# A change to a kernel

A Trainium2 kernel in raw Bass for eight cores. Each change is traced through the code before it is run; then its result is given, and at the end why.

## The inputs

From the reference program:

~~~python
D_MODEL = 1024
BATCH = 8
SEQ = 2048
DEPTH = 2
GRID_W = 64
CTX_LEN = 256
N_HEADS = 8
HEAD_DIM = 64
ATTN_W = N_HEADS * HEAD_DIM
CONV_W = 512
CONV_K = 3
NA_ROWS = 8
NA_COLS = 16
D_FF = 2816
N_EXPERTS = 8
TOP_K = 2
N_DENSE = (DEPTH + 1) // 2
N_MOE = DEPTH // 2
PROJ_W = 3 * ATTN_W + 3 * CONV_W
EPS = 1e-6
NEG_INF = -1e30
kernel_name = "hybrid_natten_shortconv_moe_dit_block"
def setup_inputs(seed: int = 0) -> dict:
    key = jax.random.key(seed)
    ks = jax.random.split(key, 26)
    f32 = jnp.float32
    D = D_MODEL
    def nrm(k, shape, scale):
        return jax.random.normal(k, shape, f32) * scale
    return {
        "x": nrm(ks[0], (BATCH, SEQ, D), 1.0),
        "c": nrm(ks[1], (BATCH, D), 1.0),
        "ctx": nrm(ks[2], (BATCH, CTX_LEN, D), 1.0),
        "c_ctx": nrm(ks[3], (D,), 1.0),
        "w_ada": nrm(ks[4], (DEPTH, D, 6 * D), 0.5 * D ** -0.5),
        "b_ada": nrm(ks[5], (DEPTH, 6 * D), 0.02),
        "norm_mix": 1.0 + nrm(ks[6], (DEPTH, D), 0.02),
        "norm_ffn": 1.0 + nrm(ks[7], (DEPTH, D), 0.02),
        "w_in": nrm(ks[8], (DEPTH, D, PROJ_W), D ** -0.5),
        "w_conv": nrm(ks[9], (DEPTH, CONV_K, CONV_W), CONV_K ** -0.5),
        "rpb": nrm(ks[10], (DEPTH, N_HEADS, 2 * NA_ROWS - 1, 2 * NA_COLS - 1), 0.2),
        "w_attn_out": nrm(ks[11], (DEPTH, ATTN_W, D), ATTN_W ** -0.5),
        "w_conv_out": nrm(ks[12], (DEPTH, CONV_W, D), CONV_W ** -0.5),
        "w_gate": nrm(ks[13], (DEPTH, D, 2 * D), D ** -0.5),
        "b_gate": nrm(ks[14], (DEPTH, 2 * D), 0.02),
        "w_out": nrm(ks[15], (DEPTH, D, D), D ** -0.5),
        "w_ffn_gate": nrm(ks[16], (N_DENSE, D, D_FF), D ** -0.5),
        "w_ffn_up": nrm(ks[17], (N_DENSE, D, D_FF), D ** -0.5),
        "w_ffn_down": nrm(ks[18], (N_DENSE, D_FF, D), D_FF ** -0.5),
        "w_router": nrm(ks[19], (N_MOE, D, N_EXPERTS), D ** -0.5),
        "w_exp_gate": nrm(ks[20], (N_MOE, N_EXPERTS, D, D_FF), D ** -0.5),
        "w_exp_up": nrm(ks[21], (N_MOE, N_EXPERTS, D, D_FF), D ** -0.5),
        "w_exp_down": nrm(ks[22], (N_MOE, N_EXPERTS, D_FF, D), D_FF ** -0.5),
        "norm_final": 1.0 + nrm(ks[23], (D,), 0.02),
    }
~~~

## The kernel

This version passes the check below. Parts that the changes do not touch are left out, as marked.

~~~python
from contextlib import ExitStack
import numpy as np
import concourse.bass as bass
import concourse.mybir as mybir
from concourse.bass_utils import run_bass_kernel_spmd
F32 = mybir.dt.float32
BF16 = mybir.dt.bfloat16
I32 = mybir.dt.int32
AF = mybir.ActivationFunctionType
ALU = mybir.AluOpType
AX = mybir.AxisListType
D = 1024
S_LAT = 2048
L_CTX = 256
T_ALL = S_LAT + L_CTX
DFF = 2816
NE = 8
NV = 304
TILES = [(0, 512), (512, 512), (1024, 512), (1536, 512), (2048, 256)]
GROUPS = [(0, 4), (4, 4), (8, 4), (12, 4), (16, 3), (19, 3)]
NEG = -1e30
BT = 128
NB = 39
NSA, NSB = 15, 3
# ... lines 25 to 28 left out
for _n, _w in (("wdesc", 8), ("thr", 16), ("bio", NB), ("sio", NS), ("pio", 1), ("seg", 128), ("iq", 128), ("tk", 32), ("ust", 128)):
    RC[_n] = (_o, _w)
    _o += _w
NRC = _o
# ... lines 33 to 38 stand in the diff
        self.name = name
        self.w = None
        self.r = []
class Chan:
# ... lines 43 to 46 left out
class Eng:
# ... lines 48 to 60 left out
    def sync_for(self, reads, writes, own=False):
        for b in reads:
            if b.w is not None:
                ch, cnt = b.w
                if ch is self.chan and self.is_pe:
                    continue
                self._wait(ch, cnt)
        for b in writes:
            if b.w is not None:
                ch, cnt = b.w
                if ch is not self.chan:
                    self._wait(ch, cnt)
            for ch, cnt in b.r:
                if ch is not self.chan or own:
                    self._wait(ch, cnt)
# ... lines 76 to 87 left out
    def op(self, fn, reads=(), writes=(), own=False):
        self.sync_for(reads, writes, own)
        ins = fn(self.eng)
        ins.then_inc(self.chan.sem, 1)
        self.chan.count += 1
        self._mark((self.chan, self.chan.count), reads, writes)
        return ins
# ... lines 95 to 98 left out
    def gather(self, chan, out, in_, idx, rows, reads=(), writes=()):
# ... lines 100 to 106 left out
    def scatter_add(self, chan, out, in_, idx, rows, reads=(), writes=()):
# ... lines 108 to 118 left out
    def dma(self, chan, out, in_, reads=(), writes=()):
        self.sync_for(reads, writes)
        ins = self.eng.dma_start(out=out, in_=in_)
        ins.then_inc(chan.sem, 16)
        chan.count += 16
        self._mark((chan, chan.count), reads, writes)
        return ins
# ... lines 126 to 134 left out
        self.sp = Eng(self, "sp", nc.sync)
# ... lines 136 to 149 left out
        self.lo = 16512
# ... lines 151 to 177 left out
        for _ in range(n):
# ... lines 179 to 189 left out
class Ring:
# ... lines 191 to 207 left out
    def get(self, j, ahead=None):
        upto = min(len(self.jobs), j + (self.n if ahead is None else ahead))
        while self.emitted < upto:
            i = self.emitted
            s = i % self.n
            for (off, a, b, src) in self.jobs[i]:
                dst = self.t[s][:, off:off + b] if a == 0 else self.view(s, off, a, b)
                self.q.dma(self.c[s], dst, src, writes=[self.b[s]])
# ... lines 216 to 218 left out
def build():
    nc = bass.Bass("TRN2", target_bir_lowering=False)
    def din(name, shape):
        return nc.dram_tensor(name, shape, F32, kind="ExternalInput").ap()
    xT_d = din("xT", [D, S_LAT])
# ... lines 224 to 231 stand in the diff
    wmix_d = din("wmix", [2, 19, 128, 3072])
    wffn_d = din("wffn", [8, 3, 128, 3072])
    wea_d = din("wea", [NE * NSA * 128, 4096])
    web_d = din("web", [NE * NSB * 128, 2048])
    rc_d = din("rc", [128, NRC])
    out_d = nc.dram_tensor("out", [S_LAT, D], F32, kind="ExternalOutput").ap()
    wa_d = nc.dram_tensor("wa16", [NE * NSA * 128, 4096], BF16).ap()
    wb_d = nc.dram_tensor("wb16", [NE * NSB * 128, 2048], BF16).ap()
    hs_d = nc.dram_tensor("hs", [S_LAT, D], BF16).ap()
    xk_d = nc.dram_tensor("xtok", [S_LAT + 128, D], F32).ap()
    with ExitStack() as ctx:
        fw = FW(nc, ctx)
        pe, act, dve, pool, sp = fw.pe, fw.act, fw.dve, fw.pool, fw.sp
        def sbt(stack, name, shape, dt):
            return fw.arena.take(stack, "s_" + name, shape, dt)
        def sbh(stack, name, shape, dt):
            return fw.arena.take(stack, "s_" + name, shape, dt, hi=True)
        xT = sbh(ctx, "xT", [128, 8, T_ALL], F32)
# ... lines 250 to 252 left out
        def hv(k, ti):
            t0, N = TILES[ti]
# ... lines 255 to 260 left out
        identb = sbt(ctx, "identb", [128, 128], BF16)
# ... lines 262 to 274 left out
        b_vecs, b_mod, b_amod, b_cond = Buf("vecs"), Buf("mod"), Buf("amod"), Buf("cond")
        b_const = Buf("const")
        b_idn = Buf("idn")
# ... lines 278 to 281 left out
        psbig = ctx.enter_context(nc.psum_tensor("psbig", [128, 3072], F32))
        banks = [psbig[:, i * 512:(i + 1) * 512] for i in range(6)]
        bbank = [Buf(f"pb{i}") for i in range(6)]
        ptb = [ctx.enter_context(nc.psum_tensor(f"ptb{i}", [128, 1024], BF16)) for i in range(2)]
        bptb = [Buf(f"ptb{i}") for i in range(2)]
        bank_i = [0]
        nb_mod = [5]
# ... lines 289 to 326 left out
        b_vecs.w = (ch_misc, ch_misc.count)
        b_idn.w = (ch_idb, ch_idb.count)
# ... lines 329 to 331 left out
        def load_xt(t):
            t0, N = TILES[t]
# ... lines 334 to 340 left out
        def mod_finish(l, pm, bpm, m0, m1, n):
            o0 = l * 96 + m0 * 2
            w_ = (m1 - m0) * 2
            dve.op(lambda e: e.tensor_tensor(out=modsb[:, o0:o0 + w_], in0=pm[:, m0 * 2:m1 * 2], in1=vecs[:, 16 + o0:16 + o0 + w_], op=ALU.add),
                   reads=[bpm, b_vecs], writes=[b_modl[l]])
            idx = 1 if n == 0 else 4
            no = (208 if n == 0 else 224) + l * 8
            for w in range(2):
                dve.op(lambda e: e.scalar_tensor_tensor(out=am4[:, l, n, :, w], in0=mod4[:, l, idx, :, w], scalar=1.0,
                                                        in1=vecs[:, no:no + 8], op0=ALU.add, op1=ALU.mult),
                       reads=[b_modl[l], b_vecs], writes=[b_amodl[l]])
# ... lines 352 to 358 stand in the diff
                slab = ring1.view(s, 0, 8, 128)
                o = m * 2
                for k in range(8):
                    pe.op(lambda e: e.matmul(pm[:, o:o + 2], lhsT=slab[:, k, :], rhs=condS[:, 2 * k:2 * k + 2],
                                             start=(k == 0), stop=(k == 7)),
                          reads=[bs, b_cond], writes=[bpm])
                if i == 31:
                    mod_finish(0, pm, bpm, 16, 48, 1)
# ... lines 367 to 522 left out
        for l in range(2):
# ... lines 524 to 530 left out
            if not last:
                mix_jobs(ring, l, tl_q)
                with ExitStack() as ps:
# ... lines 534 to 540 left out
                    sp._wait(wr0.c[1], 16)
                    load_xt(2)
                    sp._wait(wr0.c[3], 16)
# ... lines 544 to 546 left out
                    pm, bpm = banks[4], bbank[4]
                    for m in range(16):
                        s, bs = wr0.get(m // 4)
# ... lines 550 to 555 left out
                    mod_finish(0, pm, bpm, 0, 16, 0)
                    for e_ in (act, dve, pool, sp):
                        e_._wait(pe.chan, pe.chan.count)
            with ExitStack() as mix:
                fw.arena.take(mix, f"s_mixpad{l}x", [128, 6144], BF16)
                halves = [[t for t in tl_q if t < 2], [t for t in tl_q if t >= 2]]
                wo_groups = WO_GROUPS
                yaT = sbt(mix, f"yaT{l}", [128, 4, S_LAT if last else T_ALL], BF16)
                bya = [Buf(f"ya{j}") for j in range(4)]
# ... lines 565 to 716 stand in the diff
                            if hp == 0:
                                gn.to(9 * (ti + 2))
                            if ti in tl_q:
                                p_, bp_ = nb()
# ... lines 721 to 735 stand in the diff
                            nc4 = N // 128
                            for c in range(nc4):
                                for k in range(8):
# ... lines 739 to 760 stand in the diff
                    fw.barrier()
                with ExitStack() as cm:
                    ycT = sbt(cm, f"ycT{l}", [128, 4, S_LAT if last else T_ALL], BF16)
                    byc = [[Buf(f"yc{j}_{t}") for t in range(5)] for j in range(4)]
                    nb_mod[0] = 6
                    with ExitStack() as cv:
                        z = sbt(cv, f"z{l}", [128, S_LAT if last else T_ALL], F32)
# ... lines 768 to 790 stand in the diff
                            cast(1 if last else 2)
                            w_bg, w_cg, w_u = ring.view(s, 0, 8, 128), ring.view(s, 1024, 8, 128), ring.view(s, 2048, 8, 128)
                            for ti in tl_q:
                                t0, N = TILES[ti]
                                pss = []
                                for wv in (w_bg, w_cg, w_u):
                                    p_, bp_ = nb()
                                    for k in range(8):
                                        pe.op(lambda e: e.matmul(p_[:, :N], lhsT=wv[:, k, :], rhs=hv(k, ti),
                                                                 start=(k == 0), stop=(k == 7)),
                                              reads=[bs, bh[k][ti]], writes=[bp_])
                                    pss.append((p_, bp_))
                                act.op(lambda e: e.activation(out=bgs[:, t0:t0 + N], in_=pss[0][0][:, :N], func=AF.Copy),
                                       reads=[pss[0][1]], writes=[bbgs[ti]])
                                cc = t1[ci % 2]
                                bcc = bt1[ci % 2]
# ... lines 807 to 818 stand in the diff
                        jb = 8
                        g5 = None
                        for hi, hf in enumerate(halves):
                            if hi == 1:
                                nb_mod[0] = 5
                                bank_i[0] = 0
                                g5 = tok_norm(range(12), L) if last else norm_mod(l, 1, halves[0])
                                if last:
                                    woE = sbt(mg, "woE", [128, 2048], BF16)
# ... lines 828 to 831 left out
                            for m in range(8):
                                s, bs = ring.get(jb)
# ... lines 834 to 838 left out
                                for ti in hf:
                                    t0, N = TILES[ti]
                                    for half, (w_g, w_y, ysrc, bysrc) in enumerate(((w_g1, w_a, yaT, bya), (w_g2, w_c, ycT, byc))):
# ... lines 842 to 849 left out
                                        act.op(lambda e: e.activation(out=t1[half][:, :N], in_=pg[:, :N], func=AF.Sigmoid,
                                                                      bias=vcol(248 + l * 16 + half * 8 + m), scale=1.0),
# ... lines 852 to 999 left out
        nb_mod[0] = 5
        bank_i[0] = 0
# ... lines 1002 to 1013 left out
        qb = [scr[:, 704 + i * 32:704 + (i + 1) * 32] for i in range(4)]
# ... lines 1015 to 1019 left out
        def vop(fn, reads=(), writes=None):
# ... lines 1021 to 1161 left out
        def stage_gu(s):
            b, q = divmod(s, 6)
            N = 512 if q < 5 else 256
# ... lines 1165 to 1178 left out
        def stage_t(s):
            b, q = divmod(s, 6)
            m = 4 if q < 5 else 2
            x = s % 2
            n = tp[0] % 2
            tp[0] += 1
            for i in range(m):
                pe.op(lambda e: e.transpose(out=ptb[n][:, i * 128:(i + 1) * 128], in_=actb[x][:, i * 128:(i + 1) * 128], identity=identb[:]),
                      reads=[b_ab[x], b_idn], writes=[bptb[n]])
            act.op(lambda e: e.activation(out=act_t[x][:, 0:m * 128], in_=ptb[n][:, 0:m * 128], func=AF.Copy), reads=[bptb[n]], writes=[b_at[x]])
        def stage_d(s):
            b, q = divmod(s, 6)
            m = 4 if q < 5 else 2
            x = s % 2
            j = slabs(q)[2]
            for h in range(2):
                for i in range(m):
                    pe.op(lambda e: e.matmul(accs[h][:, :], lhsT=act_t[x][:, i * 128:(i + 1) * 128], rhs=W[j][:, i * 1024 + h * 512:i * 1024 + (h + 1) * 512],
                                             start=(q == 0 and i == 0), stop=(q == 5 and i == m - 1)),
                          reads=[b_at[x], bW[j]], writes=[b_acc[h]])
                if q == 5:
                    dve.op(lambda e: e.scalar_tensor_tensor(out=yst[b % 2][:, h * 512:(h + 1) * 512], in0=accs[h][:, :], scalar=L["wsl"][:, b:b + 1],
                                                            in1=g2b[:, h * 512:(h + 1) * 512], op0=ALU.mult, op1=ALU.mult),
                           reads=[b_acc[h], L["babc"], L["bwsl"]], writes=[b_ys[b % 2]])
# ... lines 1203 to 1240 left out
        for c in range(16):
            i4, i2 = c % 4, c % 2
# ... lines 1243 to 1251 left out
            sp.dma(ch_out[i4], out_d[c * 128:(c + 1) * 128, :], ob[i4][:], reads=[b_ob[i4]])
        for c in ch_out:
            sp._wait(c, c.count)
        fw.barrier()
    return nc
def _fm(v):
    v = np.asarray(v, np.float32)
    return np.ascontiguousarray(v.reshape(-1, 128).T)
def _prep_shared(inp):
# ... lines 1261 to 1279 stand in the diff
    wa = wa.reshape(2, 8, 128, 12, 512).transpose(0, 3, 2, 1, 4)
    sh["wada"] = np.ascontiguousarray(wa.reshape(2, 12, 128, 4096)[0, 0:4])
    wam = f(inp["w_ada"]).reshape(2, 8, 128, 48, 128).transpose(0, 3, 2, 1, 4).reshape(2, 48, 128, 1024)
    sh["wadaM"] = np.ascontiguousarray(np.concatenate([wam[0, 16:], wam[1]], axis=0))
    rc = np.zeros((128, NRC), np.float32)
    def put(n, v):
        o, w = RC[n]
        rc[:, o:o + w] = np.broadcast_to(v, (128, w))
    put("ust", np.triu(np.ones((128, 128), np.float32), 1))
# ... lines 1289 to 1293 left out
    put("tk", np.tile(np.arange(16), 2)[None] * 128.0 + np.arange(128)[:, None] + 1.0)
    put("pio", np.arange(128)[:, None])
    put("seg", np.tile((np.arange(16) > 0), 8)[None])
# ... lines 1297 to 1303 left out
        for hp in range(4):
# ... lines 1305 to 1313 left out
        for gi, (m0, cnt) in enumerate(WO_GROUPS):
# ... lines 1315 to 1318 left out
        for gi, (j0, G) in enumerate(GR):
# ... lines 1320 to 1341 left out
def _prep_vecs(inp, b):
    v = np.zeros((128, NV), np.float32)
    c = _fm(inp["c"][b])
    cc = _fm(inp["c_ctx"])
    v[:, 0:16] = np.stack([c, cc], axis=2).reshape(128, 16)
    for l in range(2):
        ba = _fm(inp["b_ada"][l])
        v[:, 16 + l * 96:16 + (l + 1) * 96] = np.stack([ba, ba], axis=2).reshape(128, 96)
        v[:, 208 + l * 8:216 + l * 8] = _fm(inp["norm_mix"][l])
        v[:, 224 + l * 8:232 + l * 8] = _fm(inp["norm_ffn"][l])
        v[:, 248 + l * 16:264 + l * 16] = _fm(inp["b_gate"][l])
        wc = np.asarray(inp["w_conv"][l], np.float32)
        for tap in range(3):
# ... lines 1355 to 1360 stand in the diff
    cx = np.asarray(inp["ctx"], np.float32)
# ... lines 1362 to 1368 stand in the diff
    return maps
def kernel(**inputs):
    nc = build()
# ... lines 1372 to 1375 stand in the diff
~~~

## The check

Each version is built for the chip and then run in the instruction-level simulator with its race detector on. The run must end, and the outputs must be finite and agree with the reference within bounds. A version can fail by a data race, a semaphore race, a deadlock, NaN or inf, wrong values, a read of memory that it has not written, or a refusal by the build. The simulator fills memory that was never written with NaN and refuses most reads of bytes that still belong to an earlier tile.

## Change 1, to the kernel above

~~~diff
--- before.py
+++ after.py
@@ -33,6 +33,11 @@
 NRCS = NRC - 128
 GR = [(0, 3), (3, 3), (6, 3), (9, 3), (12, 3), (15, 3), (18, 2), (20, 2)]
 WO_GROUPS = [(0, 2), (2, 3), (5, 3)]
+COLK = [(0, 2)] + [(c - 1, 3) for c in range(1, 7)] + [(6, 2)]
+BOFF = {("L", 0): (0, 2, 192), ("I", 0): (384, 3, 192), ("R", 0): (960, 2, 192),
+        ("L", 1): (1344, 2, 128), ("I", 1): (1600, 3, 128), ("R", 1): (1984, 2, 128)}
+NBI = 2240
+RTG = [(0, 2), (1, 1), (1, 2), (0, 3)]
 class Buf:
     __slots__ = ("name", "w", "r")
     def __init__(self, name=""):
@@ -224,8 +229,8 @@
     ctxT_d = din("ctxT", [D, L_CTX])
     vecs_d = din("vecs", [128, NV])
     ident_d = din("ident", [128, 128])
-    mask_d = din("mask", [128, 15 * 64])
-    bias_d = din("biasT", [2, 128, 4 * 15 * 64])
+    mask_d = din("mask", [128, NBI])
+    bias_d = din("biasT", [2, 4, 128, NBI])
     wr_d = din("wr", [128, 64])
     wada_d = din("wada", [4, 128, 4096])
     wada1_d = din("wadaM", [80, 128, 1024])
@@ -352,7 +357,7 @@
         r1off = fw.arena.lo
         sbt(ctx, "xstg1", [128, 1024], F32)
         def mod1_gen(ring1):
-            pm, bpm = banks[5], bbank[5]
+            pm, bpm = banks[4][:, 384:480], Buf("pmod")
             for i in range(80):
                 l, m = (0, 16 + i) if i < 32 else (1, i - 32)
                 s, bs = ring1.get(i)
@@ -565,152 +570,171 @@
                 with ExitStack() as at:
                     qT = sbt(at, f"qT{l}", [128, T_ALL], BF16)
                     kT = sbt(at, f"kT{l}", [128, T_ALL], BF16)
-                    Vt = sbt(at, f"Vt{l}", [128, 18, 128], BF16)
-                    biasf = sbt(at, f"biasf{l}", [128, 960], F32)
-                    biasb = sbt(at, f"biasb{l}", [128, 960], BF16)
-                    maskt = sbt(at, f"mask{l}", [128, 64], F32)
-                    Pb = [sbt(at, f"Pb{l}_{i}", [128, 832], BF16) for i in range(3)]
-                    PTs = [sbt(at, f"PTs{l}_{i}", [128, 7 * 128], BF16) for i in range(2)]
+                    Vt = sbt(at, f"Vt{l}", [128, 34, 130], BF16)
+                    biasb = sbt(at, f"biasb{l}", [128, NBI], BF16)
+                    maskt = sbt(at, f"mask{l}", [128, NBI], BF16)
+                    Pb = [sbt(at, f"Pb{l}_{i}", [128, 640], BF16) for i in range(3)]
+                    PTs = [sbt(at, f"PTs{l}_{i}", [128, 640], BF16) for i in range(2)]
+                    Ob = [sbt(at, f"Ob{l}_{i}", [128, 128], BF16) for i in range(2)]
+                    bmk = sbt(at, f"bmk{l}", [128, 128], BF16)
+                    ist = sbt(at, f"ist{l}", [128, 64], BF16)
                     nmx = [sbt(at, f"nmx{l}_{i}", [128, 1], F32) for i in range(3)]
-                    rsum = [sbt(at, f"rsum{l}_{i}", [128, 1], F32) for i in range(3)]
-                    rinv = [sbt(at, f"rinv{l}_{i}", [128, 1], F32) for i in range(3)]
+                    rinv = [sbt(at, f"rinv{l}_{i}", [128, 1], F32) for i in range(2)]
                     bq = [Buf(f"q{t}") for t in range(5)]
                     bk = [Buf(f"k{t}") for t in range(5)]
-                    bV = [Buf(f"V{t}") for t in range(5)]
-                    bbiasf, bbiasb = Buf("biasf"), Buf("biasb")
-                    bmask = Buf("mask")
+                    bV = [Buf(f"V{t}") for t in range(3)]
+                    bbiasb, bmask, bbmk = Buf("biasb"), Buf("mask"), Buf("bmk")
                     bPb = [Buf(f"Pb{i}") for i in range(3)]
                     bPTs = [Buf("PTs0"), Buf("PTs1")]
-                    bst = [Buf(f"st{i}") for i in range(3)]
-                    bO = [Buf("O0"), Buf("O1")]
+                    bnm = [Buf(f"nm{i}") for i in range(3)]
+                    bri, bOb, bO = [[Buf(f"{n}{i}") for i in range(2)] for n in ("ri", "Ob", "O")]
+                    bOT = [Buf("OT0"), Buf("OT1")]
                     ch_b = fw.chan(f"c_bias{l}")
                     ch_m = fw.chan(f"c_mask{l}")
-                    sp.dma(ch_m, maskt[:], mask_d[:, 0:64], writes=[bmask])
-                    for i in range(3):
-                        dve.op(lambda e: e.memset(Pb[i][:, 0:64], 0.0), writes=[bPb[i]])
+                    pool.dma(ch_m, maskt[:], mask_d, writes=[bmask])
+                    dve.op(lambda e: e.memset(Vt[:, :, 128:130], 1.0), writes=bV)
+                    dve.op(lambda e: e.memset(bmk[:], 0.0), writes=[bbmk])
+                    for i in range(2):
+                        dve.op(lambda e: e.memset(bmk[i * 64:(i + 1) * 64, i * 64:(i + 1) * 64], 1.0), reads=[bbmk], writes=[bbmk])
+                    dve.op(lambda e: e.tensor_tensor(out=ist[:], in0=identb[:, 0:64], in1=identb[:, 64:128], op=ALU.add),
+                           reads=[b_idn], writes=[bbmk])
+                    kL = kT[:, 0:S_LAT].rearrange("p (c s x) -> p c s x", c=8, s=4)
                     def attn_units(hp, units):
-                        yaj = yaT[:, hp, :]
                         nU = len(units)
+                        def wid(u):
+                            rt, cb = units[u]
+                            return 0 if rt is None else COLK[cb][1]
                         def S_of(u):
                             i = u % 2
-                            return psbig[:, i * 1024:i * 1024 + 768], [bbank[2 * i], bbank[2 * i + 1]]
-                        def O_of(u):
-                            i = u % 2
-                            return psbig[:, 4 * 512 + i * 128:4 * 512 + (i + 1) * 128], bO[i]
-                        def lo_of(u):
-                            return 0 if units[u][1] is not None else 512
-                        def chunks_of(u):
-                            q0, rsr = units[u]
-                            ch = []
-                            if rsr is not None:
-                                if rsr % 2 == 0:
-                                    for jn in range(4):
-                                        ch.append((64 + jn * 128, 128, rsr // 2 + jn))
-                                else:
-                                    for jn in range(4):
-                                        ch.append((jn * 128, 128, (rsr - 1) // 2 + jn))
-                                    ch.append((512, 64, (rsr - 1) // 2 + 4))
-                            ch.append((576, 128, 16))
-                            ch.append((704, 128, 17))
-                            return ch
+                            n = wid(u) * 128
+                            o = i * 1024
+                            bs = [bbank[2 * i], bbank[2 * i + 1]] if n else [bbank[2 * i + 1]]
+                            return o + 512 - n, n, bs
                         def stage_a(u):
-                            q0, rsr = units[u]
-                            S, bS = S_of(u)
-                            qti = q0 // 512
-                            if rsr is not None:
-                                k0 = rsr * 64
-                                o = rsr - q0 // 64
-                                ktis = sorted(set([k0 // 512, (k0 + 511) // 512]))
+                            rt, cb = units[u]
+                            o, n, _ = S_of(u)
+                            b0, b1 = bbank[2 * (u % 2)], bbank[2 * (u % 2) + 1]
+                            if rt is not None:
+                                w0, nc_ = COLK[cb]
+                                q0 = rt * 512 + cb * 64
+                                p0, st = RTG[rt]
+                                qb, kb = bq[0:4], bk[0:4]
                                 for par in range(2):
                                     pp = slice(par * 64, par * 64 + 64)
-                                    pe.op(lambda e: e.matmul(S[pp, 0:512], lhsT=qT[pp, q0:q0 + 64], rhs=kT[pp, k0:k0 + 512],
-                                                             start=True, stop=False, skip_group_check=True),
-                                          reads=[bq[qti]] + [bk[t] for t in ktis], writes=[bS[0]])
-                                pe.op(lambda e: e.matmul(S[:, 0:512], lhsT=identb[:], rhs=biasb[:, (o + 7) * 64:(o + 15) * 64],
+                                    pe.op(lambda e: e.matmul(psbig[pp, o:o + n].rearrange("p (c g x) -> p c g x", c=nc_, g=2), lhsT=qT[pp, q0:q0 + 64],
+                                                             rhs=kL[pp, w0:w0 + nc_, p0:p0 + st + 1:st, :], start=True, stop=False, skip_group_check=True),
+                                          reads=qb + kb, writes=[b0])
+                                kind = "L" if cb == 0 else ("R" if cb == 7 else "I")
+                                bo, _, w = BOFF[(kind, 1 if rt == 3 else 0)]
+                                z0 = 64 if rt == 1 else 0
+                                bv = biasb[:, bo:bo + nc_ * w].rearrange("p (c x) -> p c x", x=w)[:, :, z0:z0 + 128]
+                                pe.op(lambda e: e.matmul(psbig[:, o:o + n].rearrange("p (c x) -> p c x", x=128), lhsT=identb[:], rhs=bv,
                                                          start=False, stop=True, skip_group_check=True),
-                                      reads=[b_idn, bbiasb], writes=[bS[0]])
+                                      reads=[b_idn, bbiasb], writes=[b0])
+                            else:
+                                q0 = S_LAT + cb * 64
+                                qb = [bq[4]]
                             for par in range(2):
                                 pp = slice(par * 64, par * 64 + 64)
-                                pe.op(lambda e: e.matmul(S[pp, 512:768], lhsT=qT[pp, q0:q0 + 64], rhs=kT[pp, S_LAT:T_ALL],
+                                pe.op(lambda e: e.matmul(psbig[pp, o + n:o + n + 256], lhsT=qT[pp, q0:q0 + 64], rhs=kT[pp, S_LAT:T_ALL],
                                                          start=True, stop=True, skip_group_check=True),
-                                      reads=[bq[qti], bk[4]], writes=[bS[1]])
+                                      reads=qb + [bk[4]], writes=[b1])
                         def stage_max(u):
-                            S, bS = S_of(u)
-                            lo = lo_of(u)
-                            i3 = u % 3
-                            dve.op(lambda e: e.tensor_reduce(out=nmx[i3][:], in_=S[:, lo:768], axis=AX.X, op=ALU.max, negate=True),
-                                   reads=bS, writes=[bst[i3]])
+                            o, n, bS = S_of(u)
+                            dve.op(lambda e: e.tensor_reduce(out=nmx[u % 3][:], in_=psbig[:, o:o + n + 256], axis=AX.X, op=ALU.max, negate=True),
+                                   reads=bS, writes=[bnm[u % 3]])
                         def stage_exp(u):
-                            S, bS = S_of(u)
-                            lo = lo_of(u)
-                            i3 = u % 3
-                            act.op(lambda e: e.activation(out=Pb[i3][:, 64 + lo:832], in_=S[:, lo:768], func=AF.Exp,
-                                                          bias=nmx[i3][:], scale=1.0, accum_out=rsum[i3][:]),
-                                   reads=bS + [bst[i3]], writes=[bPb[i3], bst[i3]])
-                        def stage_norm(u):
-                            lo = lo_of(u)
-                            i3 = u % 3
-                            dve.op(lambda e: e.reciprocal(out=rinv[i3][:], in_=rsum[i3][:]), reads=[bst[i3]], writes=[bst[i3]])
-                            dve.op(lambda e: e.tensor_scalar(out=Pb[i3][:, 64 + lo:832], in0=Pb[i3][:, 64 + lo:832], scalar1=rinv[i3][:],
-                                                             scalar2=None, op0=ALU.mult),
-                                   reads=[bPb[i3], bst[i3]], writes=[bPb[i3]])
-                        def stage_c(u):
-                            i3 = u % 3
-                            i2 = u % 2
-                            pt, bpt = ptb[i2], bptb[i2]
-                            for jn, (c0, wd_, vt) in enumerate(chunks_of(u)):
-                                pe.op(lambda e: e.transpose(out=pt[0:wd_, jn * 128:(jn + 1) * 128], in_=Pb[i3][:, c0:c0 + wd_], identity=identb[:]),
-                                      reads=[bPb[i3], b_idn], writes=[bpt])
+                            o, n, bS = S_of(u)
+                            act.op(lambda e: e.activation(out=Pb[u % 3][:, 0:n + 256], in_=psbig[:, o:o + n + 256], func=AF.Exp,
+                                                          bias=nmx[u % 3][:], scale=1.0),
+                                   reads=bS + [bnm[u % 3]], writes=[bPb[u % 3]])
+                        def stage_t(u):
+                            pt, bpt = ptb[u % 2], bptb[u % 2]
+                            for j in range(wid(u) + 2):
+                                pe.op(lambda e: e.transpose(out=pt[:, j * 128:(j + 1) * 128], in_=Pb[u % 3][:, j * 128:(j + 1) * 128], identity=identb[:]),
+                                      reads=[bPb[u % 3], b_idn], writes=[bpt])
                         def stage_ptcopy(u):
-                            i2 = u % 2
-                            n = len(chunks_of(u))
-                            dve.op(lambda e: e.tensor_copy(out=PTs[i2][:, 0:n * 128], in_=ptb[i2][:, 0:n * 128]),
-                                   reads=[bptb[i2]], writes=[bPTs[i2]])
+                            n = (wid(u) + 2) * 128
+                            pt, bpt = ptb[u % 2], bptb[u % 2]
+                            if u % 4:
+                                act.op(lambda e: e.activation(out=PTs[u % 2][:, 0:n], in_=pt[:, 0:n], func=AF.Copy), reads=[bpt], writes=[bPTs[u % 2]])
+                            else:
+                                dve.op(lambda e: e.tensor_copy(out=PTs[u % 2][:, 0:n], in_=pt[:, 0:n]), reads=[bpt], writes=[bPTs[u % 2]])
+                        def O_of(u):
+                            o = 2048 + (u % 2) * 192
+                            return psbig[:, o:o + 129], bO[u % 2]
                         def stage_d(u):
-                            i2 = u % 2
+                            rt, cb = units[u]
                             O, bo = O_of(u)
-                            ch = chunks_of(u)
-                            n = len(ch)
-                            for jn, (c0, wd_, vt) in enumerate(ch):
-                                pe.op(lambda e: e.matmul(O, lhsT=Vt[0:wd_, vt, :], rhs=PTs[i2][0:wd_, jn * 128:(jn + 1) * 128],
-                                                         start=(jn == 0), stop=(jn == n - 1), skip_group_check=True),
-                                      reads=[bPTs[i2], bV[min(vt // 4, 4)]], writes=[bo, bbank[4]])
-                        def stage_ocopy(u):
-                            q0, rsr = units[u]
+                            vts = ([rt * 8 + COLK[cb][0] + j for j in range(COLK[cb][1])] if rt is not None else []) + [32, 33]
+                            for j, vt in enumerate(vts):
+                                pe.op(lambda e: e.matmul(O, lhsT=PTs[u % 2][:, j * 128:(j + 1) * 128], rhs=Vt[:, vt, 0:129],
+                                                         start=(j == 0), stop=(j == len(vts) - 1), skip_group_check=True),
+                                      reads=[bPTs[u % 2]] + bV, writes=[bo])
+                        def stage_o(u):
                             O, bo = O_of(u)
-                            act.op(lambda e: e.activation(out=yaj[0:64, q0:q0 + 64], in_=O[0:64, 0:64], func=AF.Copy),
-                                   reads=[bo, bbank[4]], writes=[bya[hp]])
-                            act.op(lambda e: e.activation(out=yaj[64:128, q0:q0 + 64], in_=O[64:128, 64:128], func=AF.Copy),
-                                   reads=[bo, bbank[4]], writes=[bya[hp]])
-                        for s in range(-3, nU + 1):
+                            i = u % 2
+                            dve.op(lambda e: e.reciprocal(out=rinv[i][:], in_=O[:, 128:129]), reads=[bo], writes=[bri[i]])
+                            dve.op(lambda e: e.scalar_tensor_tensor(out=Ob[i][:], in0=O[:, 0:128], scalar=rinv[i][:], in1=bmk[:], op0=ALU.mult, op1=ALU.mult),
+                                   reads=[bo, bri[i], bbmk], writes=[bOb[i]])
+                        def stage_ot(u):
+                            rt, cb = units[u]
+                            i = u % 2
+                            g = u // 4
+                            c0 = 2560 + (u % 8) * 64
+                            pe.op(lambda e: e.matmul(psbig[:, c0:c0 + 64], lhsT=Ob[i][:], rhs=ist[:], start=True, stop=True, skip_group_check=True),
+                                  reads=[bOb[i], bbmk], writes=[bOT[g % 2]])
+                            if u % 4 == 3:
+                                src = psbig[:, 2560 + (g % 2) * 256:2560 + (g % 2) * 256 + 256]
+                                if rt is None:
+                                    act.op(lambda e: e.activation(out=yaT[:, hp, S_LAT:T_ALL], in_=src, func=AF.Copy), reads=[bOT[g % 2]], writes=[bya[hp]])
+                                else:
+                                    s3 = src.rearrange("p (c x) -> p c x", c=4)
+                                    def put(gr, x0, x1, y0):
+                                        d0 = (gr // 2) * 1024 + (g % 2) * 512
+                                        dst = yaT[:, hp, d0:d0 + 512].rearrange("p (c x) -> p c x", c=4)
+                                        y = (gr % 2) * 64 + y0
+                                        act.op(lambda e: e.activation(out=dst[:, :, y:y + x1 - x0], in_=s3[:, :, x0:x1], func=AF.Copy),
+                                               reads=[bOT[g % 2]], writes=[bya[hp]])
+                                    if rt % 2 == 0:
+                                        put(rt, 0, 64, 32)
+                                    else:
+                                        put(rt, 0, 32, 32)
+                                        put((rt + 1) % 4, 32, 64, 0)
+                        for s in range(-3, nU + 3):
                             if hp or s >= 0:
                                 pump(gmod1, 1)
                             if s % 5 == 1:
                                 cast()
                             if 0 <= s < nU:
-                                stage_c(s)
+                                stage_t(s)
                             if 0 <= s + 2 < nU:
                                 stage_max(s + 2)
-                            if 0 <= s - 1 < nU:
-                                stage_ocopy(s - 1)
+                            if 0 <= s - 2 < nU:
+                                stage_o(s - 2)
+                            if 0 <= s < nU and s % 4:
+                                stage_ptcopy(s)
                             if 0 <= s + 2 < nU:
                                 stage_exp(s + 2)
-                            if 0 <= s < nU:
+                            if 0 <= s < nU and s % 4 == 0:
                                 stage_ptcopy(s)
                             if 0 <= s + 3 < nU:
                                 stage_a(s + 3)
-                            if 0 <= s + 1 < nU:
-                                stage_norm(s + 1)
-                            if 0 <= s < nU:
-                                stage_d(s)
+                            if 0 <= s - 1 < nU:
+                                stage_d(s - 1)
+                            if 0 <= s - 2 < nU:
+                                stage_ot(s - 2)
                     gmod1 = None
                     if l == 0:
                         ring1 = Ring(fw, at, "rwa1_", 4, 8 * 128, pool, dt=BF16)
                         for m in range(80):
                             ring1.add([(0, 0, 1024, wada1_d[m])])
                         gmod1 = mod1_gen(ring1)
+                    nb_mod[0] = 4
+                    bank_i[0] = 0
                     for hp in range(4):
                         s, bs = ring.get(hp)
+                        pool.dma(ch_b, biasb[:], bias_d[l, hp], writes=[bbiasb])
                         w_q, w_k, w_v = ring.view(s, 0, 8, 128), ring.view(s, 1024, 8, 128), ring.view(s, 2048, 8, 128)
                         for ti in tl_all:
                             t0, N = TILES[ti]
@@ -721,15 +745,29 @@
                                 for k in range(8):
                                     pe.op(lambda e: e.matmul(p_[:, :N], lhsT=w_q[:, k, :], rhs=hv(k, ti), start=(k == 0), stop=(k == 7)),
                                           reads=[bs, bh[k][ti]], writes=[bp_])
-                                act.op(lambda e: e.activation(out=qT[:, t0:t0 + N], in_=p_[:, :N], func=AF.Copy, scale=0.125),
-                                       reads=[bp_], writes=[bq[ti]])
+                                if ti == 4:
+                                    act.op(lambda e: e.activation(out=qT[:, t0:t0 + N], in_=p_[:, :N], func=AF.Copy, scale=0.125),
+                                           reads=[bp_], writes=[bq[ti]])
+                                else:
+                                    p3 = p_[:, :].rearrange("p (c x) -> p c x", c=4)
+                                    pr_, h_ = ti // 2, ti % 2
+                                    for rt, x0, x1, y0 in ((2 * pr_, 32, 96, 0), (2 * pr_ + 1, 96, 128, 0), ((2 * pr_ + 3) % 4, 0, 32, 32)):
+                                        q0 = rt * 512 + h_ * 256
+                                        dst = qT[:, q0:q0 + 256].rearrange("p (c x) -> p c x", c=4)
+                                        act.op(lambda e: e.activation(out=dst[:, :, y0:y0 + x1 - x0], in_=p3[:, :, x0:x1], func=AF.Copy, scale=0.125),
+                                               reads=[bp_], writes=[bq[ti]])
                             if hp == 0:
                                 gn.pump(4)
                             p_, bp_ = nb()
                             for k in range(8):
                                 pe.op(lambda e: e.matmul(p_[:, :N], lhsT=w_k[:, k, :], rhs=hv(k, ti), start=(k == 0), stop=(k == 7)),
                                       reads=[bs, bh[k][ti]], writes=[bp_])
-                            dve.op(lambda e: e.tensor_copy(out=kT[:, t0:t0 + N], in_=p_[:, :N]), reads=[bp_], writes=[bk[ti]])
+                            pr_, h_ = ti // 2, ti % 2
+                            if ti == 4:
+                                dve.op(lambda e: e.tensor_copy(out=kT[:, t0:t0 + N], in_=p_[:, :N]), reads=[bp_], writes=[bk[ti]])
+                            else:
+                                dve.op(lambda e: e.tensor_copy(out=kL[:, h_ * 4:h_ * 4 + 4, pr_:pr_ + 3:2, :], in_=p_[:, :].rearrange("p (c g x) -> p c g x", c=4, g=2)),
+                                       reads=[bp_], writes=[bk[ti]])
                             if hp == 0:
                                 gn.pump(4)
                             p_, bp_ = nb()
@@ -739,22 +777,23 @@
                                     pe.op(lambda e: e.matmul(p_[:, c * 128:(c + 1) * 128], lhsT=hv(k, ti)[:, c * 128:(c + 1) * 128],
                                                              rhs=w_v[:, k, :], start=(k == 0), stop=(k == 7)),
                                           reads=[bs, bh[k][ti]], writes=[bp_])
-                            act.op(lambda e: e.activation(out=Vt[:, ti * 4:ti * 4 + nc4, :],
+                            v0 = 32 if ti == 4 else pr_ * 16 + h_ * 4
+                            act.op(lambda e: e.activation(out=Vt[:, v0:v0 + nc4, 0:128],
                                                           in_=p_[:, :N].rearrange("p (a b) -> p a b", a=nc4), func=AF.Copy),
-                                   reads=[bp_], writes=[bV[ti]])
+                                   reads=[bp_], writes=[bV[pr_]])
+                            if ti in (1, 3):
+                                for half in range(2):
+                                    d0 = 8 if half != pr_ else 24
+                                    hs_ = slice(half * 64, half * 64 + 64)
+                                    dve.op(lambda e: e.tensor_copy(out=Vt[hs_, d0:d0 + 8, 0:128], in_=Vt[hs_, pr_ * 16:pr_ * 16 + 8, 0:128]),
+                                           reads=[bV[pr_]], writes=[bV[pr_]])
                         if hp == 0:
                             gn.drain()
-                        sp.dma(ch_b, biasf[:], bias_d[l][:, hp * 960:(hp + 1) * 960], writes=[bbiasf])
-                        for dr in range(15):
-                            dve.op(lambda e: e.tensor_tensor(out=biasb[:, dr * 64:(dr + 1) * 64], in0=biasf[:, dr * 64:(dr + 1) * 64],
-                                                             in1=maskt[:], op=ALU.add),
-                                   reads=[bbiasf, bmask], writes=[bbiasb])
-                        units = []
-                        for r in range(32):
-                            units.append((r * 64, min(max(r - 4, 0), 24)))
+                        dve.op(lambda e: e.tensor_tensor(out=biasb[:], in0=biasb[:], in1=maskt[:], op=ALU.add),
+                               reads=[bbiasb, bmask], writes=[bbiasb])
+                        units = [(rt, cb) for rt in range(4) for cb in range(8)]
                         if not last:
-                            for cq in range(4):
-                                units.append((S_LAT + cq * 64, None))
+                            units += [(None, cq) for cq in range(4)]
                         attn_units(hp, units)
                     if gmod1 is not None:
                         drain(gmod1)
@@ -768,23 +807,34 @@
                         yt = sbt(cv, f"yt{l}", [128, S_LAT if last else T_ALL], F32)
                         bgs = sbt(cv, f"bgs{l}", [128, S_LAT if last else T_ALL], BF16)
                         bz, byt, bbgs = [[Buf(f"{n}{t}") for t in range(5)] for n in ("z", "yt", "bgs")]
-                        def conv(j, ti):
-                            t0, N = TILES[ti]
-                            a, b = t0, t0 + N
+                        def nv(ap, ti):
+                            if ti == 4:
+                                return ap[:, S_LAT:T_ALL]
+                            h_ = ti % 2
+                            v = ap[:, (ti // 2) * 1024:(ti // 2) * 1024 + 1024].rearrange("p (q c x) -> p c q x", c=8, x=8)
+                            return v[:, h_ * 4:h_ * 4 + 4, :, :]
+                        def pv(ap, ti):
+                            return ap if ti == 4 else ap.rearrange("p (c q x) -> p c q x", c=4, x=8)
+                        def conv(j, tis):
+                            a = TILES[tis[0]][0]
+                            b = TILES[tis[-1]][0] + TILES[tis[-1]][1]
                             w0, w1, w2 = [vcol(280 + l * 12 + tap * 4 + j) for tap in range(3)]
-                            lo = a + 1 if ti in (0, 4) else a
-                            hi_ = b - 1 if ti in (3, 4) else b
-                            zr = [bz[t] for t in range(max(0, ti - 1), min(4, ti + 1) + 1)]
+                            lo = a + 1 if tis[0] in (0, 4) else a
+                            hi_ = b - 1 if tis[-1] in (3, 4) else b
+                            zr = [bz[4]] if tis[0] == 4 else bz[0:4]
+                            yb = byt[tis[0]]
                             dve.op(lambda e: e.tensor_scalar(out=yt[:, a:b], in0=z[:, a:b], scalar1=w1, scalar2=None, op0=ALU.mult),
-                                   reads=zr + [b_vecs], writes=[byt[ti]])
+                                   reads=zr + [b_vecs], writes=[yb])
                             dve.op(lambda e: e.scalar_tensor_tensor(out=yt[:, lo:b], in0=z[:, lo - 1:b - 1], scalar=w0, in1=yt[:, lo:b],
                                                                     op0=ALU.mult, op1=ALU.add),
-                                   reads=zr + [byt[ti]], writes=[byt[ti]])
+                                   reads=zr + [yb], writes=[yb])
                             dve.op(lambda e: e.scalar_tensor_tensor(out=yt[:, a:hi_], in0=z[:, a + 1:hi_ + 1], scalar=w2, in1=yt[:, a:hi_],
                                                                     op0=ALU.mult, op1=ALU.add),
-                                   reads=zr + [byt[ti]], writes=[byt[ti]])
-                            dve.op(lambda e: e.tensor_tensor(out=ycT[:, j, a:b], in0=bgs[:, a:b], in1=yt[:, a:b], op=ALU.mult),
-                                   reads=[bbgs[ti], byt[ti]], writes=[byc[j][ti]])
+                                   reads=zr + [yb], writes=[yb])
+                            for t in tis:
+                                t0, N = TILES[t]
+                                dve.op(lambda e: e.tensor_tensor(out=pv(ycT[:, j, t0:t0 + N], t), in0=pv(bgs[:, t0:t0 + N], t), in1=nv(yt, t), op=ALU.mult),
+                                       reads=[bbgs[t], yb], writes=[byc[j][t]])
                         ci = 0
                         for j in range(4):
                             s, bs = ring.get(4 + j)
@@ -807,12 +857,14 @@
                                 ci += 1
                                 act.op(lambda e: e.activation(out=cc[:, :N], in_=pss[1][0][:, :N], func=AF.Copy),
                                        reads=[pss[1][1]], writes=[bcc])
-                                dve.op(lambda e: e.tensor_tensor(out=z[:, t0:t0 + N], in0=cc[:, :N], in1=pss[2][0][:, :N], op=ALU.mult),
+                                dve.op(lambda e: e.tensor_tensor(out=nv(z, ti), in0=pv(cc[:, :N], ti), in1=pv(pss[2][0][:, :N], ti), op=ALU.mult),
                                        reads=[bcc, pss[2][1]], writes=[bz[ti]])
-                                if ti in (1, 2, 3):
-                                    conv(j, ti - 1)
-                                if ti in (3, 4):
-                                    conv(j, ti)
+                                if ti == 2:
+                                    conv(j, [0, 1])
+                                if ti == 3:
+                                    conv(j, [2, 3])
+                                if ti == 4:
+                                    conv(j, [4])
                         fw.barrier()
                     with ExitStack() as mg:
                         mergedT = sbt(mg, f"mrg{l}", [128, 8, 1024 if last else 1280], BF16)
@@ -1261,19 +1313,31 @@
     f = lambda a: np.ascontiguousarray(np.asarray(a, np.float32))
     sh = {}
     sh["ident"] = np.eye(128, dtype=np.float32)
-    qc = np.arange(64)
-    cs = np.clip(qc - 8, 0, 48)
-    kc = np.arange(64)
-    inwin = (kc[None, :] >= cs[:, None]) & (kc[None, :] < cs[:, None] + 16)
-    m = np.where(inwin, np.float32(0.0), np.float32(NEG)).astype(np.float32)
-    m = np.broadcast_to(m[None, :, None, :], (2, 64, 15, 64)).reshape(128, 15 * 64)
-    sh["mask"] = np.ascontiguousarray(m)
     rpb = f(inp["rpb"])
-    dc = np.clip(kc[None, :] - qc[:, None], -15, 15) + 15
-    g = rpb[:, :, :, dc]
-    g = g.reshape(2, 4, 2, 15, 64, 64)
-    g = g.transpose(0, 2, 4, 1, 3, 5)
-    sh["biasT"] = np.ascontiguousarray(g.reshape(2, 128, 4 * 15 * 64))
+    mask = np.zeros((128, NBI), np.float32)
+    bias = np.zeros((2, 4, 128, NBI), np.float32)
+    for (kind, edge), (o, ncb, w) in BOFF.items():
+        cb = {"L": 0, "I": 2, "R": 7}[kind]
+        w0 = COLK[cb][0]
+        rr, cq = np.arange(64) // 8, np.arange(64) % 8
+        rt = 3 if edge else 0
+        qr = (8 * rt + 4 + rr) % 32
+        qcol = 8 * cb + cq
+        gs = (0, 3) if edge else ((0, 1, 0) if w == 192 else (0, 1))
+        for c in range(ncb):
+            for gi, g in enumerate(gs):
+                kr, kcol = 8 * g + rr, 8 * (w0 + c) + cq
+                rs_ = np.clip(qr - 4, 0, 24)
+                cs_ = np.clip(qcol - 8, 0, 48)
+                ok = ((kr[None] >= rs_[:, None]) & (kr[None] < rs_[:, None] + 8) & (kcol[None] >= cs_[:, None]) & (kcol[None] < cs_[:, None] + 16))
+                dr = np.clip(kr[None] - qr[:, None], -7, 7) + 7
+                dc = np.clip(kcol[None] - qcol[:, None], -15, 15) + 15
+                a = o + c * w + gi * 64
+                mask[:, a:a + 64] = np.tile(np.where(ok, np.float32(0.0), np.float32(NEG)), (2, 1))
+                g_ = rpb[:, :, dr, dc].reshape(2, 4, 2, 64, 64)
+                bias[:, :, :, a:a + 64] = g_.reshape(2, 4, 128, 64)
+    sh["mask"] = mask
+    sh["biasT"] = bias
     wr = f(inp["w_router"])[0]
     sh["wr"] = np.ascontiguousarray(wr.reshape(8, 128, 8).transpose(1, 0, 2).reshape(128, 64))
     wa = f(inp["w_ada"])
@@ -1355,6 +1419,7 @@
             v[:, 280 + l * 12 + tap * 4:280 + l * 12 + tap * 4 + 4] = _fm(wc[tap])
     v[:, 240:248] = _fm(inp["norm_final"])
     return v
+PERM = np.arange(S_LAT).reshape(2, 2, 8, 8, 8).transpose(0, 3, 1, 2, 4).reshape(-1)
 def make_in_maps(inp):
     sh = _prep_shared(inp)
     x = np.asarray(inp["x"], np.float32)
@@ -1362,7 +1427,7 @@
     maps = []
     for b in range(8):
         d = dict(sh)
-        d["xT"] = np.ascontiguousarray(x[b].T)
+        d["xT"] = np.ascontiguousarray(x[b][PERM].T)
         d["ctxT"] = np.ascontiguousarray(cx[b].T)
         d["vecs"] = _prep_vecs(inp, b)
         maps.append(d)
@@ -1372,4 +1437,6 @@
     maps = make_in_maps(inputs)
     res = run_bass_kernel_spmd(nc, maps, core_ids=list(range(8)))
     out = np.stack([r["out"] for r in res.results], axis=0)
-    return out.astype(np.float32)
+    res_ = np.empty_like(out)
+    res_[:, PERM] = out
+    return res_.astype(np.float32)
~~~

### Trace

1. Hunks in order.
- Constants `COLK`, `BOFF`, `NBI = 2240`, `RTG`; `mask_d` and `bias_d` reshaped.
- `mod1_gen`: `pm` moves from bank 5 to `banks[4][:, 384:480]` under a fresh `Buf("pmod")`.
- Attention: `Vt` [128,34,130], `bmk`, `ist`, `Ob`. S sits in banks 0-3. O sits at 2048 and 2240 (bank 4) under `bO`. The new `stage_ot` uses 2560-3072 (bank 5) under `bOT`. The pipeline is reordered.
- `nb_mod[0] = 4`; casting DMAs on `pool`; permuted q/k/V copies; in-place mask add.
- Conv through `nv`/`pv`.
- Host: mask, bias, `PERM`.

2. Shapes. `BOFF` ends run 384, 960, 1344, 1600, 1984, 2240, which equals `NBI`. For cb=3, n=384, so S is 128-512 in bank 0 and the context part is 512-768 in bank 1. Odd u uses 1152-1792. No matmul output crosses a bank. `Pb` needs 384+256=640 columns and has 640. In `kL`, rt=3 gives `0:4:3`, groups 0 and 3; rt=1 gives `1:3:1`. Both yield g=2, matching the output view. Token order agrees too: within a tile the position is c·128+g·64+row·8+col, and `nv` splits the natural order with q=16, x=8 to the same [4,16,8].

3. Operand legality. The fp32-to-bf16 DMAs for `maskt` and `biasb` are on `pool`; the Trainium skill, "DMA: Bandwidth & Descriptors", allows casts only from that queue. `stage_o` has one PSUM tensor input. The `Vt[hs_]` copies keep the same partitions on both sides. `pm` is 96 columns wide and m reaches 47, so `o + 2` = 96 fits. Both O slots (2048-2177, 2240-2369) and `pm` (2432-2528) are disjoint in columns but all lie in bank 4, 2048-2560.

4. Who writes `Vt` before the first read? ACT writes slots 0-7 (ti 0,1), 16-23 (ti 2,3) and 32-33. For pr_=0, half 0 goes to slot 24 and half 1 to slot 8. For pr_=1, half 0 goes to slot 8 and half 1 to slot 24. All 34 slots are filled on all partitions, and columns 128:130 come from the memset. `stage_d` reads all of `bV`, which closes it.

5. Is bank 4 still guarded as a bank? The old `stage_d` wrote `[bo, bbank[4]]` and the old `stage_ocopy` read `[bo, bbank[4]]`. Those entries made each PE write into bank 4 follow the evacuation of the other slot. The new lines are `writes=[bo]` and `reads=[bo]`; `bbank[4]` has left both, and its waits went with it. The Trainium skill, "PSUM — Partial Sum Buffer", states that two engines on one bank and quadrant collide even at disjoint columns, so the guard has to be per bank. All accesses here span 128 partitions.

6. First trips, hp=0.
- s=1: `stage_d(0)` writes O0 at 2048.
- s=2, DVE order: `stage_max(4)`, then `stage_o(0)`, which is `reciprocal` and `scalar_tensor_tensor` reading O0. PE order: `stage_t(2)`, `stage_a(5)`, `stage_d(1)`, `stage_ot(0)`.
- `stage_d(1)` writes 2240-2369. Its waits are `bPTs[1]` (written by ACT at s=1, since 1 % 4 is nonzero), `bV`, and `bO[1]`, which has no reader yet in this call.
- `stage_a(5)` writes banks 2 and 3, whose readers are `stage_max(3)` and `stage_exp(3)` from s=1. `stage_t(2)` waits on `bPb[2]` (ACT) and on `bptb[0]`, read by the DVE copy at s=0.
- The newest DVE instruction that PE waits for ahead of `stage_d(1)` is therefore `stage_max(3)`, which DVE issues before `stage_o(0)`.
- The reverse direction: `stage_o(0)` waits on `bO[0].w`, the last matmul of `stage_d(0)`, and `stage_max(4)` waits on `stage_a(4)`. Neither reaches `stage_d(1)`.
- The first PE wait on `stage_o(0)` is `bOb[0]` in `stage_ot(0)`, issued after `stage_d(1)`.

PE writes to bank 4 and DVE reads of bank 4 are unordered at s=2: a PSUM bank conflict.

7. Middle and last trips. At s=17, `stage_o(15)` reads O1 while `stage_d(16)` writes O0. `stage_d(16)` waits on `bO[0]` readers (`stage_o(14)`, s=16) and on `bPTs[0]`, the DVE copy at s=16. Both precede `stage_o(15)` on DVE, so the pair stays open. With nU=36 the last such pair is s=36: `stage_o(34)` against `stage_d(35)`. The gap recurs on every unit of every head pair.

8. `pm` in bank 4. From s=0, `pump(gmod1, 1)` issues matmuls into 2432-2528 under `pmod`. At s=3 they lead the PE stream, right after `stage_ot(0)`, which waited for `stage_o(0)`, so that read is covered. `stage_o(1)` of s=3 waits for `stage_d(1)` and, through `stage_max(5)`, for `stage_a(5)`. All of those precede the s=3 `pm` matmuls, so these matmuls and the read of O1 are a second unordered pair. `mod_finish` at i=31 reads `pm` on DVE under `pmod` only, against later `stage_d` writes. `pm` also inherits no history from `bbank[4]`, but the explicit `e_._wait(pe.chan, ...)` after `mod_finish(0, pm, bpm, 0, 16, 0)` does not make PE wait for that DVE read; the lines of the norm generator, which `gn` runs in between, are left out.

9. Written bits in bank 4. Each `pm` group of 8 matmuls and each `stage_d` group is issued without another `start=True` inside it, and matmuls run in program order. A new group clears bits only, and finished data stays readable. The values survive this sharing.

10. Bank 5. At s=5, `stage_ot(3)` writes 2752-2816 and ACT then copies 2560-2816 under `bOT[0]`. At s=6, `stage_ot(4)` writes 2816-2880 under `bOT[1]`. Is PE ordered after that ACT copy? PE at s=6 waits in `stage_a(9)` on `stage_exp(7)`, issued at s=5 before the copy. `stage_d(5)` waits on the ACT `stage_ptcopy(5)`, also issued earlier in s=5. `stage_ot(4)` waits on DVE's `stage_o(4)`, which follows `stage_max(8)` and carries no wait on that copy. This is a third conflict, met later than step 6.

11. Same-engine neighbours on DVE. `memset(bmk[...])` reads `bbmk`, so it waits for the full memset. The `ist` write only lists `bbmk` as written, but `stage_o` waits on the newest count of the in-order queue. `rinv` is guarded by `bri`. The mask add waits on both DMA channels, and the next `pool.dma` into `biasb` waits on PE's readers through `bbiasb`. In conv, `conv(j, [0, 1])` reads z up to column 1024, which ti=2 writes (columns 0-31 of row 16) before the call. `byt[0]` and `byt[2]` guard disjoint ranges.

12. Weighing. Shapes, engines and first writes hold, so the build and the projections should get through. The earliest fault is step 6: bank 4 written by `stage_d(1)` while `stage_o(0)` reads it, with no semaphore path in either direction on any schedule, caused by dropping `bbank[4]`. Steps 8 and 10 add further conflicts of the same kind on banks 4 and 5. SBUF growth (`Vt`, `maskt`, `biasb`) cannot be summed, as the arena lines are left out. The forecast is a PSUM bank conflict reported in layer 0 attention, first head pair.

Verdict before the run: it fails with a data race (chance of passing: 7 in 100).

### Result

The version failed with a data race.

~~~text
PsumBankConflict: PSUM bank conflict (core 0): DVE READ(psbig) and the earlier PE WRITE(psbig) both use PSUM bank 4, partitions 0-31, and nothing orders them: the earlier instruction is PE instruction #469 and engine DVE is only synchronized with PE instructions through #446.
Prior Instruction I-1048 :  PE Matmult out=[dt.float32@psbig_set+2240:[[3072, 128], [1, 129]]] in=[dt.bfloat16@s_Vt0_274_set+4290:[[4420, 128], [1, 129]], dt.bfloat16@s_PTs0_1_281_set+512:[[640, 128], [1, 128]]] start_tensor_calc=False stop_tensor_calc=True tile_size=(128, 128) tile_position=(0, 0)  update:S[s_pe]++1
Current Instruction I-1030 : DVE Reciprocal out=[dt.float32@s_rinv0_0_289_set:[[1, 128], [1, 1]]] in=[dt.float32@psbig_set+2176:[[3072, 128], [1, 1]]]  update:S[s_dve]++1
~~~

## Trying a fix

Step 6 found this fault: PE #469, writing from column 2240, is `stage_d(1)`; the DVE `Reciprocal` at 2176 is `stage_o(0)`, with PE known only through #446. Bank 4, including `pm`, and bank 5 (steps 8, 10) each need one whole-bank guard.

~~~diff
--- before.py
+++ after.py
@@ -358,5 +358,5 @@
         sbt(ctx, "xstg1", [128, 1024], F32)
         def mod1_gen(ring1):
-            pm, bpm = banks[4][:, 384:480], Buf("pmod")
+            pm, bpm = banks[4][:, 384:480], bbank[4]
             for i in range(80):
                 l, m = (0, 16 + i) if i < 32 else (1, i - 32)
@@ -589,5 +589,6 @@
                     bnm = [Buf(f"nm{i}") for i in range(3)]
                     bri, bOb, bO = [[Buf(f"{n}{i}") for i in range(2)] for n in ("ri", "Ob", "O")]
-                    bOT = [Buf("OT0"), Buf("OT1")]
+                    bO = [bbank[4], bbank[4]]
+                    bOT = [bbank[5], bbank[5]]
                     ch_b = fw.chan(f"c_bias{l}")
                     ch_m = fw.chan(f"c_mask{l}")
~~~

Both O slots and `pm` now share `bbank[4]`, both output groups `bbank[5]`. Each PE write waits for earlier reads of its bank, each read for the newest write, and earlier users of the banks are inherited. Every wait names a count already issued, so no deadlock should follow. Column ranges and SBUF sizes stay the same. The remaining risk is a second fault in unprinted code, such as the norm generator's bank choice under `nb_mod[0] = 4`, or in later phases not yet reached. Chance of passing: 80 in 100.

The patched version passed the check.

The run confirms the patch as a whole; no run tested the bank 4 and bank 5 guards separately, and the patched version was not run on a chip. It cures the fault: `sync_for` now orders each PE write in these banks against earlier reads. It gives up the overlap in which PE fills one slot, or `pm`, while DVE reads another in bank 4, and the like in bank 5. All parts of the change stay.

## Why change 1 failed

The rule comes from the Trainium skill, "PSUM — Partial Sum Buffer": two engines on one bank and quadrant collide even at disjoint columns. Before the change, `writes=[bo, bbank[4]]` in `stage_d` and `reads=[bo, bbank[4]]` in `stage_ocopy` put both slots under one guard for the bank. The same page says that such an overlap on a chip raises `PSUM_COLLISION` and that colliding reads mostly return wrong data (not run on a chip).

The trace in hindsight. Step 6 decided it, on the waits that step 5 found removed. One part of step 6 is false: "PE order: `stage_t(2)`, `stage_a(5)`, `stage_d(1)`, `stage_ot(0)`" omits the `pm` matmuls that `pump(gmod1, 1)` likely issues first at s=2. The listed stages give 15 PE instructions up to the end of `stage_d(1)`, while the message's gap is 469 − 446 = 23, which fits eight more from one `pump`. Those matmuls write bank 4 with no order against `stage_o(0)`, so step 8's conflict likely opens at s=2, before the s=3 pair that it traced. Step 8 rested on left-out lines (`pump`, the tail of `mod1_gen`).

Step 2 is false on `cb=3`: `units` gives it u = 8·rt + 3, which is odd, so its S is 1152-1536 in bank 2 and its context part 1536-1792 in bank 3; the range 128-512 belongs to `cb` 2, 4 and 6. No output crosses a bank either way.

Step 12 could not sum SBUF; the runs settle that, since the failing version built and ran into attention, and the patched version, with the same tile sizes, passed. The conflicts of steps 8 and 10 were mended together with that of step 6, so no run showed either of them alone.

To carry over. When a change places several PSUM regions in one bank under separate `Buf` guards, or drops `bbank[...]` from a reads or writes list, list every access to that bank by PE, DVE and ACT, background generators included. Check that a semaphore path orders any two accesses of the same bank and quadrant that come from different engines; reads and writes both count, and so does a DVE read against an ACT read.
